# Moving the low-part weight split of the gate-round tiles from GpSimd to the Vector engine in the PEER expert phase

A Trainium2 kernel in raw Bass, reviewed for correctness before it was run.

## The reference

~~~python
import jax, jax.numpy as jnp
from jax import lax
import numpy as np
D_MODEL = 1024
BATCH = 1
SEQ = 512
DEPTH = 1
MIX_WIDTH = D_MODEL
A_HEADS = 4
A_WIDTH = MIX_WIDTH // 2
A_HEAD_DIM = A_WIDTH // A_HEADS
CHUNK = 128
B_WIDTH = MIX_WIDTH - A_WIDTH
CONV_WIDTH = 3
IN_WIDTH = 2 * A_WIDTH + 3 * B_WIDTH
MEM_LEN = 256
X_HEADS = 4
X_HEAD_DIM = D_MODEL // X_HEADS
PEER_HEADS = 8
N_KEYS = 128
N_EXPERTS = N_KEYS * N_KEYS
PEER_TOPK = 16
D_KEY = 256
HALF_KEY = D_KEY // 2
PEER_BLOCK = 128
LN_EPS = 1e-5
DN_ALPHA = (2 * DEPTH) ** 0.25
DN_BETA = (8 * DEPTH) ** -0.25
kernel_name = "hybrid_sgu_shortconv_xattn_peer_deepnorm"
def _layernorm(x, g, b):
    xf = x.astype(jnp.float32)
    mu = jnp.mean(xf, axis=-1, keepdims=True)
    var = jnp.mean(jnp.square(xf - mu), axis=-1, keepdims=True)
    y = (xf - mu) * lax.rsqrt(var + LN_EPS) * g.astype(jnp.float32) + b.astype(jnp.float32)
    return y.astype(x.dtype)
def _gelu(x):
    return jax.nn.gelu(x, approximate=False)
def _hybrid_mixer(x, w_in, b_in, sgu_g, sgu_b, w_spatial, b_spatial, conv_w, w_out):
    bsz, seq, _ = x.shape
    z = jnp.einsum('bsd,de->bse', x, w_in) + b_in
    u_a, v_a, h_b, gate_b, gate_c = jnp.split(
        z, [A_WIDTH, 2 * A_WIDTH, 2 * A_WIDTH + B_WIDTH, 2 * A_WIDTH + 2 * B_WIDTH], axis=-1)
    u_a = _gelu(u_a)
    v_a = _gelu(v_a).reshape(bsz, seq // CHUNK, CHUNK, A_HEADS, A_HEAD_DIM)
    v_a = _layernorm(v_a, sgu_g, sgu_b)
    causal = jnp.tril(jnp.ones((CHUNK, CHUNK), dtype=bool))
    ws = jnp.where(causal[None], w_spatial, 0.0)
    mixed = jnp.einsum('hts,bcshd->bcthd', ws, v_a) + b_spatial.T[:, :, None]
    y_a = u_a * mixed.reshape(bsz, seq, A_WIDTH)
    zc = gate_c * h_b
    conv = lax.conv_general_dilated(
        zc, conv_w, window_strides=(1,), padding=((CONV_WIDTH - 1, 0),),
        dimension_numbers=('NWC', 'WIO', 'NWC'), feature_group_count=B_WIDTH)
    y_b = gate_b * conv
    y = jnp.concatenate([y_a, y_b], axis=-1)
    return jnp.einsum('bse,ed->bsd', y, w_out)
def _cross_attention(x, mem, w_q, w_kv, w_o):
    bsz, seq, _ = x.shape
    q = jnp.einsum('bsd,de->bse', x, w_q).reshape(bsz, seq, X_HEADS, X_HEAD_DIM)
    kv = jnp.einsum('bmd,de->bme', mem, w_kv).reshape(bsz, mem.shape[1], 2, X_HEADS, X_HEAD_DIM)
    k, v = kv[:, :, 0], kv[:, :, 1]
    scores = jnp.einsum('bshk,bmhk->bhsm', q, k).astype(jnp.float32) * (X_HEAD_DIM ** -0.5)
    p = jax.nn.softmax(scores, axis=-1).astype(x.dtype)
    o = jnp.einsum('bhsm,bmhk->bshk', p, v).reshape(bsz, seq, D_MODEL)
    return jnp.einsum('bsd,de->bse', o, w_o)
def _peer(x, w_query, sub_keys, w_down, w_up):
    bsz, seq, _ = x.shape
    n_tok = bsz * seq
    xt = x.reshape(n_tok, D_MODEL)
    q = jnp.einsum('td,de->te', xt, w_query).reshape(n_tok, PEER_HEADS, 2, HALF_KEY)
    sc = jnp.einsum('thpk,hpnk->thpn', q, sub_keys).astype(jnp.float32)
    va, ia = lax.top_k(sc[:, :, 0], PEER_TOPK)
    vb, ib = lax.top_k(sc[:, :, 1], PEER_TOPK)
    cand = (va[..., :, None] + vb[..., None, :]).reshape(n_tok, PEER_HEADS, PEER_TOPK * PEER_TOPK)
    top, flat = lax.top_k(cand, PEER_TOPK)
    expert = (jnp.take_along_axis(ia, flat // PEER_TOPK, axis=-1) * N_KEYS
              + jnp.take_along_axis(ib, flat % PEER_TOPK, axis=-1))
    gate = jax.nn.softmax(top, axis=-1).astype(x.dtype)
    n_blk = n_tok // PEER_BLOCK
    hk = PEER_HEADS * PEER_TOPK
    expert = expert.reshape(n_blk, PEER_BLOCK, hk)
    gate = gate.reshape(n_blk, PEER_BLOCK, hk)
    def block(args):
        xb, eb, gb = args
        act = _gelu(jnp.einsum('tkd,td->tk', w_down[eb], xb))
        return jnp.einsum('tk,tkd->td', gb * act, w_up[eb])
    out = lax.map(block, (xt.reshape(n_blk, PEER_BLOCK, D_MODEL), expert, gate))
    return out.reshape(bsz, seq, D_MODEL)
def _normal(k, shape, scale):
    return jax.random.normal(k, shape, jnp.float32) * scale
def setup_inputs(seed: int = 0) -> dict:
    key = jax.random.key(seed)
    ks = jax.random.split(key, 24)
    L, D = DEPTH, D_MODEL
    return {
        "x": _normal(ks[0], (BATCH, SEQ, D), 1.0),
        "mem": _normal(ks[1], (BATCH, MEM_LEN, D), 1.0),
        "w_in": _normal(ks[2], (L, D, IN_WIDTH), D ** -0.5),
        "b_in": _normal(ks[3], (L, IN_WIDTH), 0.02),
        "sgu_g": 1.0 + _normal(ks[4], (L, A_HEADS, A_HEAD_DIM), 0.02),
        "sgu_b": _normal(ks[5], (L, A_HEADS, A_HEAD_DIM), 0.02),
        "w_spatial": _normal(ks[6], (L, A_HEADS, CHUNK, CHUNK), CHUNK ** -0.5),
        "b_spatial": 1.0 + _normal(ks[7], (L, A_HEADS, CHUNK), 0.02),
        "conv_w": _normal(ks[8], (L, CONV_WIDTH, 1, B_WIDTH), CONV_WIDTH ** -0.5),
        "w_mix_out": _normal(ks[9], (L, MIX_WIDTH, D), MIX_WIDTH ** -0.5 * DN_BETA),
        "ln1_g": 1.0 + _normal(ks[10], (L, D), 0.02),
        "ln1_b": _normal(ks[11], (L, D), 0.02),
        "w_xq": _normal(ks[12], (L, D, D), D ** -0.5),
        "w_xkv": jnp.concatenate([_normal(ks[13], (L, D, D), D ** -0.5),
                                  _normal(ks[14], (L, D, D), D ** -0.5 * DN_BETA)], axis=-1),
        "w_xo": _normal(ks[15], (L, D, D), D ** -0.5 * DN_BETA),
        "ln2_g": 1.0 + _normal(ks[16], (L, D), 0.02),
        "ln2_b": _normal(ks[17], (L, D), 0.02),
        "w_pq": _normal(ks[18], (L, D, PEER_HEADS * D_KEY), D ** -0.5),
        "sub_keys": _normal(ks[19], (L, PEER_HEADS, 2, N_KEYS, HALF_KEY), HALF_KEY ** -0.5),
        "w_down": _normal(ks[20], (L, N_EXPERTS, D), D ** -0.5),
        "w_up": _normal(ks[21], (L, N_EXPERTS, D), DN_BETA),
        "ln3_g": 1.0 + _normal(ks[22], (L, D), 0.02),
        "ln3_b": _normal(ks[23], (L, D), 0.02),
    }
def reference(x, mem, w_in, b_in, sgu_g, sgu_b, w_spatial, b_spatial, conv_w, w_mix_out,
              ln1_g, ln1_b, w_xq, w_xkv, w_xo, ln2_g, ln2_b, w_pq, sub_keys, w_down, w_up,
              ln3_g, ln3_b):
    for l in range(DEPTH):
        h = _hybrid_mixer(x, w_in[l], b_in[l], sgu_g[l], sgu_b[l], w_spatial[l], b_spatial[l],
                          conv_w[l], w_mix_out[l])
        x = _layernorm(DN_ALPHA * x + h, ln1_g[l], ln1_b[l])
        h = _cross_attention(x, mem, w_xq[l], w_xkv[l], w_xo[l])
        x = _layernorm(DN_ALPHA * x + h, ln2_g[l], ln2_b[l])
        h = _peer(x, w_pq[l], sub_keys[l], w_down[l], w_up[l])
        x = _layernorm(DN_ALPHA * x + h, ln3_g[l], ln3_b[l])
    return x
_drawn_inputs = setup_inputs
def setup_inputs(seed=0):
    import zlib
    import numpy as np
    out = dict(_drawn_inputs(seed))
    spreads = {}
    factors = {'sgu_g': 3.437, 'sgu_b': 3.823, 'b_spatial': 3.081, 'ln3_g': 2.823, 'ln3_b': 2.91}
    for name, (base, spread) in spreads.items():
        noise = np.random.default_rng([zlib.crc32(name.encode()), seed]).standard_normal(out[name].shape)
        drawn = base * np.exp(spread * noise) if base else spread * noise
        out[name] = __import__('jax').numpy.asarray(drawn.astype(out[name].dtype))
    for name, factor in factors.items():
        out[name] = (out[name] * factor).astype(out[name].dtype)
    return out
~~~

## The kernel before

This version passed the check below.

Parts that the change does not touch are left out, as marked.

~~~python
import concourse.bass as bass
from concourse import mybir
from contextlib import ExitStack
from itertools import accumulate
F32 = mybir.dt.float32
F32R = mybir.dt.float32r
BF16 = mybir.dt.bfloat16
F16 = mybir.dt.float16
U32 = mybir.dt.uint32
ALU = mybir.AluOpType
ACT = mybir.ActivationFunctionType
AX = mybir.AxisListType
P = 128
D = 1024
S = 512
M = 256
KC = D // P
TB = S // P
MB = M // P
AH = 4
XH = 4
XD = D // XH
PH = 8
NK = 128
NS = 2 * PH
TOPK = 16
EPS = 1e-5
ALPHA = 2.0 ** 0.25
HALF = D // 2
NEG = -3.0e38
U_K, U_VA, U_CONV, U_UA, U_MIX, U_V, U_XQ, U_XO, FRONT_UNITS = 0, 8, 12, 24, 28, 36, 44, 52, 60
LN1_ORDER = (2, 3, 0, 1)
RING = 4
X_UNIT = 6
class Count:
    def __init__(self, sem):
        self.sem, self.n = sem, 0
    def up(self, ins):
        ins.then_inc(self.sem, 1)
        self.n += 1
        return self.n
def held(eng, sem, value, passed):
    eng.wait_ge(sem, value)
    eng.sem_inc(passed, 1)
class Ring:
    def __init__(self, nc, ctx, name, t, units):
        self.nc, self.units, self.raw, self.w_hi, self.w_lo = nc, units, t["raw"], t["w_hi"], t["w_lo"]
        self.raw_full = [ctx.enter_context(nc.semaphore(f"{name}_raw_full{i}")) for i in range(RING)]
        self.hi_done = ctx.enter_context(nc.semaphore(f"{name}_hi_done"))
        self.split_done = ctx.enter_context(nc.semaphore(f"{name}_split_done"))
    def load_first(self, sp, s):
        sp.dma_start(self.raw[:, s, :], self.units[s]).then_inc(self.raw_full[s], 16)
    def high_first(self, act, s):
        act.wait_ge(self.raw_full[s], 16)
        self.nc.scalar.activation(self.w_hi[:, s, :], self.raw[:, s, :], ACT.Copy).then_inc(self.hi_done, 1)
    def low_first(self, pool, s):
        pool.wait_ge(self.hi_done, s + 1)
        self.nc.gpsimd.tensor_tensor(self.w_lo[:, s, :], self.raw[:, s, :], self.w_hi[:, s, :].bitcast(F32),
                                     ALU.subtract).then_inc(self.split_done, 1)
def front_block(nc, t, units, ring, next_ring):
    b_hi, b_lo, ps, ident = t["b_hi"], t["b_lo"], t["ps"], t["ident"]
    ctx = ExitStack()
    with ctx:
        def sb(name, shape, dt=F32):
            return ctx.enter_context(nc.sbuf_tensor(name, shape, dt))
        def sem(name):
            return ctx.enter_context(nc.semaphore(name))
        raw, w_hi, w_lo, raw_full, hi_done, split_done = (
            ring.raw, ring.w_hi, ring.w_lo, ring.raw_full, ring.hi_done, ring.split_done)
        xt_raw = sb("xt_raw", [P, KC, S])
        xres = sb("xres", [P, TB, D])
# ... lines 72 to 127 left out
        def _(sp):
# ... lines 129 to 132 left out
            for u in range(1, 2 * RING):
                if u >= RING:
                    sp.wait_ge(split_done, u + 1 - RING)
                if u == X_UNIT:
                    sp.dma_start(xt_raw[:], t["x_t"]).then_inc(x_full, 16)
                sp.dma_start(raw[:, u % RING, :], units[u]).then_inc(raw_full[u % RING], 16)
            with sp.Fori(2, FRONT_UNITS // RING) as r:
                for s in range(RING):
                    sp.wait_ge(split_done, RING * r + (s + 1 - RING))
                    sp.dma_start(raw[:, s, :], units[bass.ds(RING * r + s, 1)].rearrange("o p n -> (o p) n")
                                 ).then_inc(raw_full[s], 16)
# ... lines 144 to 146 left out
            for s in range(RING):
                sp.wait_ge(split_done, FRONT_UNITS + (s + 1 - RING))
                next_ring.load_first(sp, s)
            sp.wait_ge(x2_ready, TB)
            sp.dma_start(t["x2_d"].rearrange("b p d -> p b d"), xres[:]).then_inc(t["x2_stored"], 16)
        @block.gpsimd
        def _(pool):
            def split_low(r, s):
                u = RING * r + s
                held(pool, hi_done, u + 1, passed_pool)
                nc.gpsimd.tensor_tensor(w_lo[:, s, :], raw[:, s, :], w_hi[:, s, :].bitcast(F32),
                                        ALU.subtract).then_inc(split_done, 1)
            with pool.Fori(0, U_VA // RING) as r:
                for s in range(RING):
                    split_low(r, s)
            pool.wait_ge(par_full, 16 * 8)
            nc.gpsimd.affine_select(out=wst[:], in_=wst[:], pattern=[[0, AH], [1, P]], compare_op=ALU.is_ge,
                                    fill=0.0, base=0, channel_multiplier=-1).then_inc(ws_ready, 1)
            with pool.Fori(U_VA // RING, FRONT_UNITS // RING) as r:
                for s in range(RING):
                    split_low(r, s)
            for s in range(RING):
                pool.wait_ge(unit_done, FRONT_UNITS + (s + 1 - RING))
                next_ring.low_first(pool, s)
        @block.scalar
        def _(act):
            highs = iter(range(FRONT_UNITS))
            def high_parts(until):
                for u in highs:
# ... lines 176 to 180 left out
                    if u + 1 == until:
                        return
            high_parts(1)
            for i in range(2):
# ... lines 185 to 267 left out
        def _(pe):
            def mm3(out, l_hi, l_lo, r_hi, r_lo, start, stop):
                nc.tensor.matmul(out, l_hi, r_hi, start=start, stop=False)
                nc.tensor.matmul(out, l_hi, r_lo, start=False, stop=False)
                return nc.tensor.matmul(out, l_lo, r_hi, start=False, stop=stop)
            def by_token(u0, n, banks, x_hi_, x_lo_, order, first=0, part_ready=None, blockwise=False):
                def part(i, b):
                    k, s = (first + i) % n, (u0 + i) % RING
                    for h in range(2):
                        c, tk = slice(h * HALF, (h + 1) * HALF), slice(b * P, (b + 1) * P)
                        last = mm3(ps[:, banks + 2 * b + h, :], x_hi_[:, k, tk], x_lo_[:, k, tk],
                                   w_hi[:, s, c], w_lo[:, s, c], i == 0, i == n - 1)
                    return last
                def ready(i):
                    pe.wait_ge(split_done, u0 + i + 1)
                    if part_ready is not None:
                        pe.wait_ge(part_ready, i + 1)
                whole = n - 3 if blockwise else n
# ... lines 286 to 307 left out
            def by_channel(u, bank, x_hi_, x_lo_, tokens=S, halves=None):
                pe.wait_ge(split_done, u + 1)
                s = u % RING
                for k in range(KC):
                    if halves is not None and k % (KC // 2) == 0:
                        pe.wait_ge(halves, 2 * k // KC + 1)
                    c = slice(k * P, (k + 1) * P)
# ... lines 315 to 321 left out
            for u in range(4):
                pe.wait_ge(split_done, U_VA + u + 1)
                s = (U_VA + u) % RING
                for i in range(2):
# ... lines 326 to 409 left out
        def _(dve):
# ... lines 411 to 427 left out
            def layer_norm(u0, full, turn, ready, order, in_bank=(), after=lambda b: None):
                def banks(b):
                    return ps[:, 2 * b:2 * b + 2, :]
                def wide(x):
                    return x.rearrange("p (i c) -> p i c", i=2)
                def statistics(b, ready):
                    dve.wait_ge(res_added, ready)
# ... lines 435 to 613 left out
PAIRS = 64
PAIR_ROWS = ((0, 1, 16, 0), (1, 4, 8, 16), (4, 8, 4, 40), (8, 16, 1, 56))
# ... lines 616 to 698 left out
def score_parts(nc, ctx, t, units, ring, next_ring, room):
    b_hi, b_lo, ps = t["b_hi"], t["b_lo"], t["ps"]
    def sem(name):
        return ctx.enter_context(nc.semaphore(name))
    raw, w_hi, w_lo, raw_full, hi_done, split_done = (
        ring.raw, ring.w_hi, ring.w_lo, ring.raw_full, ring.hi_done, ring.split_done)
    sizes = (RING * S, NS * NK, RING * S, TB * NK, RING * TB * TOPK, RING * TB * TOPK)
    ends = list(accumulate(sizes))
# ... lines 707 to 717 left out
    def scores_sp(sp):
        sp.wait_ge(t["x2_stored"], 16)
        sp.dma_start(skt, t["skt"]).then_inc(skt_full, 16)
        with sp.Fori(1, rounds) as r:
            for s in range(RING):
                sp.wait_ge(split_done, RING * r + (s + 1 - RING))
                sp.dma_start(raw[:, s, :], units[bass.ds(RING * r + s, 1)].rearrange("o p n -> (o p) n")
                             ).then_inc(raw_full[s], 16)
        for s in range(RING):
            sp.wait_ge(split_done, NS + (s + 1 - RING))
            next_ring.load_first(sp, s)
        for s in range(RING):
            sp.wait_ge(next_ring.split_done, s + 1)
            sp.dma_start(raw[:, s, :], next_ring.units[RING + s]).then_inc(next_ring.raw_full[s], 16)
    def scores_pool(pool):
        def split_low(r, s):
            u = RING * r + s
            held(pool, hi_done, u + 1, passed_pool)
            nc.gpsimd.tensor_tensor(w_lo[:, s, :], raw[:, s, :], w_hi[:, s, :].bitcast(F32),
                                    ALU.subtract).then_inc(split_done, 1)
        with pool.Fori(1, rounds) as r:
            for s in range(RING):
                split_low(r, s)
        for s in range(RING):
            pool.wait_ge(unit_done, NS + (s + 1 - RING))
            next_ring.low_first(pool, s)
    def scores_pe(pe):
        def queries(r, s):
            u = RING * r + s
            pe.wait_ge(split_done, u + 1)
            for k in range(KC):
                c = slice(k * P, (k + 1) * P)
# ... lines 750 to 753 left out
        def scores(r, s, first=False):
            u = RING * r + s
            pe.wait_ge(qs_ready, u + 1)
            if not first:
                pe.wait_ge(sc_ready, u - (RING - 1))
            for b in range(TB):
# ... lines 760 to 778 left out
        for s in range(RING):
            pe.wait_ge(next_ring.split_done, s + 1)
            pe.wait_ge(qs_ready, NS + (s + 1 - RING))
            down_tile(nc, t, next_ring, s).then_inc(t["down_done"], 1)
    def scores_act(act):
# ... lines 784 to 788 left out
        def queries_out(r, s, first):
            u = RING * r + s
            act.wait_ge(unit_done, u + 1)
            if not first:
                act.wait_ge(ss_done, u - (RING - 1))
            nc.scalar.activation(qs[:, s, :], ps[:, s, :], ACT.Copy).then_inc(qs_ready, 1)
# ... lines 795 to 804 left out
    def scores_dve(dve):
# ... lines 806 to 808 left out
        with dve.Fori(0, rounds) as r:
# ... lines 810 to 823 left out
            done()
    return sc_ready, scores_sp, scores_pool, scores_pe, scores_act, scores_dve
DB = TB - 1
DT = DB * P
GB = TB - 1
HK = PH * TOPK
TILES = NK
RT = 8
RJ = 2
HT = RT // 2
GSCALE = 2.0 ** 15
W4 = RING
ACTS = 4
ROWS = 4
LEAD = 11
BLOCK_TILES = 32
CHOICE_TILES = 16
EXP_TILE = 6
TURN_TILE = 14
SPLIT_TILE = 120
ROUNDS = P // RT
PIECES = 16
HS = 5
GG = 4
KEPT = DB - 1
PB = NK // PIECES
XB = 6
PICK_BANK = 5
def down_tile(nc, t, ring, s):
    out, b_hi, b_lo = t["ps"][:, s, 0:DT], t["b_hi"], t["b_lo"]
    for c in range(KC):
# ... lines 855 to 857 left out
        last = nc.tensor.matmul(out, ring.w_lo[:, s, w], b_hi[:, c, 0:DT], start=False, stop=c == KC - 1)
    return last
CHOICE_DOTS = 10
BLOCK_DOTS = tuple(range(1, 17)) + (16,) + tuple(range(17, 31)) + (31, 31, 31)
def dot_steps():
    steps = []
    for b in range(DB):
        steps += [LEAD + BLOCK_TILES * b + i for i in BLOCK_DOTS]
    first = LEAD + BLOCK_TILES * DB
    left = HK - len(steps)
    return steps + [first + i * (TILES - first) // left for i in range(left)]
def peer_block(nc, t, units, out, query_ring, ring):
    b_hi, b_lo, ps, ident = t["b_hi"], t["b_lo"], t["ps"], t["ident"]
    ctx = ExitStack()
    with ctx:
        def sb(name, shape, dt=F32):
            return ctx.enter_context(nc.sbuf_tensor(name, shape, dt))
        def sem(name):
            return ctx.enter_context(nc.semaphore(name))
        raw, w_hi, w_lo, raw_full, hi_done, split_done = (
            ring.raw, ring.w_hi, ring.w_lo, ring.raw_full, ring.hi_done, ring.split_done)
        act_t = sb("act_t", [P, ACTS, DT])
        gmat = sb("gmat", [P, NK, P])
# ... lines 881 to 890 left out
             "flat": sb("flat", [P, PH, TOPK], U32), "fi": fi,
             "fif": sb("fif", [P, 2, PH, TOPK]), "ab": sb("ab", [P, 2, PH, TOPK]),
             "ex": sb("ex", [P, PH, TOPK]), "gsum": sb("gsum", [P, PH]), "iota": sb("iota", [P, P])}
        gate_h = sb("gate_h", [P, PH, TOPK], F16)
        k["place"] = ps[:, PICK_BANK, 0:2 * HK].rearrange("p (s h i) -> p s h i", s=2, h=PH)
        k["keys"] = ps[:, PICK_BANK, 2 * HK:4 * HK].rearrange("p (h s i) -> p h s i", s=2, h=PH)
        cols = sb("cols", [P, 4, P], F16)
        rows = sb("rows", [P, ROWS, D])
        expert, gate, dn = t["expert"], t["gate"], t["dn"]
        ef = gparts[:, 2].rearrange("p h k -> p (h k)")
        coef = gparts[:, 0].rearrange("p h k -> p (h k)")
        bst, mv, vc, sd = sb("bst3", [P, 2 * TB, 6]), sb("mv3", [P, TB, 2]), sb("vc3", [P, TB]), sb("sd3", [P, TB])
        rc, nt = sb("rc3", [P, TB]), sb("nt3", [P, 2, TB])
        xb_in = b_hi[:, :, DT:].bitcast(F32)
        xb = ps[:, XB:XB + 2, :]
        acc = ps[:, XB:XB + 2, :]
        h_t = c0[:].rearrange("p h c -> p (h c)")[:, 0:HS * DT].rearrange("p (s j) -> p s j", s=HS)
        gate_u = [x[:].rearrange("p b s i -> p (b s i)").rearrange("p (b u j) -> p b u j", b=KEPT, u=GG)
                  for x in (t["v16"], t["i16"])]
        flat_g = gmat[:].rearrange("p b j -> p (b j)")
        xres = flat_g[:, 0:TB * D].rearrange("p (b d) -> p b d", b=TB)
        lng, lnb = flat_g[:, TB * D:TB * D + D], flat_g[:, TB * D + D:TB * D + 2 * D]
        late_tiles = (TB + 2) * D // P
        def h_slot(of, s):
            return of[:, DB * (s % 2):DB * (s % 2) + DB, DT:] if s < 2 else of[:, DB * (s % 2):DB * (s % 2) + DB, 0:P]
        tile_done = t["down_done"]
        gelu_done = sem("gelu3_done")
        act_stored = [sem(f"act_stored{i}") for i in range(ACTS)]
        exp_in, exp_out = sem("exp_in"), sem("exp_out")
        k["exp_in"] = exp_in
        const_full, xb_ready = sem("const_full"), sem("xb_ready")
        experts_ready, row_free = sem("experts_ready"), sem("row3_free")
        row_full = [sem(f"row3_full{i}") for i in range(ROWS)]
        picks_ready, picks_turned, cols_ready = sem("picks_ready"), sem("picks_turned"), sem("cols_ready")
        eq_step, gb_step, gb_ready, half_done, half_free = (
            sem("eq_step"), sem("gb_step"), sem("gb_ready"), sem("half_done"), sem("half_free"))
        gate_stored = sem("gate_stored")
        act_full = [sem(f"act_full{i}") for i in range(HS)]
        gate_full = [sem(f"gate_full{i}") for i in range(2)]
        h_ready, h_hi_done, h_split = sem("h_ready"), sem("h_hi_done"), sem("h_split")
        coef_done, x2_full, ln_full = sem("coef_done"), sem("x2_full"), sem("ln3_full")
        xb_full = sem("xb_full")
        block_done, res_added = sem("block4_done"), sem("res4_added")
        var_ready, sd_ready, res_ready, out_done = sem("var4_ready"), sem("sd4_ready"), sem("res_ready"), sem("out_done")
        dve_step = sem("dve3_step")
        sc_ready, scores_sp, scores_pool, scores_pe, scores_act, scores_dve = score_parts(
            nc, ctx, t, units, query_ring, ring, flat_g[:, 0:8192])
        block = ctx.enter_context(nc.Block())
        dots = dot_steps()
        tail = LEAD + BLOCK_TILES * DB
        def asked(step):
            in_rounds = step < tail and (step - LEAD) % BLOCK_TILES >= CHOICE_TILES
            return max(LEAD, step + (2 if in_rounds else 1))
        gathers = [asked(dots[m - ROWS]) if m >= ROWS else LEAD for m in range(HK)]
        halves = 2 * ROUNDS
        @block.sync
        def _(sp):
            scores_sp(sp)
            def load(u):
                sp.wait_ge(split_done, u - W4 + 1)
                src = t["down_t"][u] if u < TILES else t["up_t"][u - TILES]
                sp.dma_start(raw[:, u % W4, :], src).then_inc(raw_full[u % W4], 16)
            def load_act(j):
                if j >= HS:
                    sp.wait_ge(h_split, j - HS + 1)
                sp.wait_ge(act_stored[j % ACTS], 16 * (j // ACTS) + 16)
                sp.dma_start(h_t[:, j % HS, :], t["act_d"][j]).then_inc(act_full[j % HS], 16)
            def load_gates(g):
                if g >= 2:
                    sp.wait_ge(h_ready, 2 * GG * (g - 1))
                sp.dma_start(gate_u[g % 2], t["gate_d"][:, :, g * GG * P:(g + 1) * GG * P].rearrange(
                    "b a (u j) -> a b u j", u=GG)).then_inc(gate_full[g % 2], 16)
            sp.dma_start(k["iota"][:], t["iota"].partition_broadcast(P)).then_inc(const_full, 16)
            sp.dma_start(xb_in, t["x2_d"][GB].rearrange("p (c j) -> p c j", c=KC)).then_inc(xb_full, 16)
            for u in range(TILES):
                sp.wait_ge(gelu_done, u + 1)
                sp.dma_start(t["act_d"][u], act_t[:, u % ACTS, :]).then_inc(act_stored[u % ACTS], 16)
                load(u + 2 * W4)
                if u == TILES - 24:
                    sp.wait_ge(picks_ready, DB)
                    sp.wait_ge(gate_stored, 16 * PIECES * KEPT)
                    load_gates(0)
                    load_gates(1)
                    for j in range(HS):
                        load_act(j)
            for j in range(HS, 2 * W4):
                load_act(j)
            load_gates(2)
            for j in range(TILES - 2 * W4):
                load(TILES + j + 2 * W4)
                load_act(j + 2 * W4)
                if j % GG == GG - 1 and j // GG + 3 < TILES // GG:
                    load_gates(j // GG + 3)
                if j == TILES - 16:
                    sp.wait_ge(h_ready, 2 * late_tiles)
                    sp.dma_start(xres[:, 0:DB, :], t["x2_d"][0:DB].rearrange("b p d -> p b d")).then_inc(x2_full, 16)
                    sp.dma_start(lng, t["ln3_g"].partition_broadcast(P)).then_inc(ln_full, 16)
                    sp.dma_start(lnb, t["ln3_b"].partition_broadcast(P)).then_inc(ln_full, 16)
            for b in range(TB):
                sp.wait_ge(res_ready, b + 1)
                sp.dma_start(out[0, b * P:(b + 1) * P, :], xres[:, b, :]).then_inc(out_done, 16)
            sp.wait_ge(out_done, 16 * TB)
        @block.gpsimd
        def _(pool):
            scores_pool(pool)
            def split_low(u):
                s = u % W4
                pool.wait_ge(hi_done, u + 1)
                nc.gpsimd.tensor_tensor(w_lo[:, s, :], raw[:, s, :], w_hi[:, s, :].bitcast(F32),
                                        ALU.subtract).then_inc(split_done, 1)
            def gather(r):
                j, m = r % ROWS, r % HK
                if r >= ROWS:
                    pool.wait_ge(row_free, r - ROWS + 1)
                nc.gpsimd.indirect_dma_start(rows[:, j, :], None, t["w_down"] if r < HK else t["w_up"],
                                             bass.IndirectOffsetOnAxis(ap=expert[:, m:m + 1], axis=0)
                                             ).then_inc(row_full[j], 16)
            for u in range(TILES):
                if 0 < u < SPLIT_TILE:
                    split_low(u + W4 - 1)
                if u == LEAD:
                    pool.wait_ge(experts_ready, 1)
                for m in range(HK):
                    if min(gathers[m], TILES - 1) == u:
                        gather(m)
            for j in range(TILES):
                if j == 0:
                    for m in range(ROWS - 1):
                        gather(HK + m)
                if j + ROWS - 1 < HK:
                    gather(HK + ROWS - 1 + j)
        @block.scalar
        def _(act):
            scores_act(act)
            def high_part(u):
                act.wait_ge(raw_full[u % W4], 16 * (u // W4) + 16)
                act.wait_ge(tile_done, u - W4 + 1)
                nc.scalar.activation(w_hi[:, u % W4, :], raw[:, u % W4, :], ACT.Copy).then_inc(hi_done, 1)
            def gelu(u):
                act.wait_ge(tile_done, u + 1)
                if u >= ACTS:
                    act.wait_ge(act_stored[u % ACTS], 16 * (u // ACTS))
                nc.scalar.activation(act_t[:, u % ACTS, :], ps[:, u % W4, 0:DT], ACT.Gelu).then_inc(gelu_done, 1)
            def exponent(i):
                act.wait_ge(exp_in, i)
                nc.scalar.activation(k["ex"][:], k["ex"][:], ACT.Exp).then_inc(exp_out, 1)
            def gate_out(b, rho):
                for i in range(2):
                    act.wait_ge(half_done, halves * b + 2 * rho + i + 1)
                    c = slice(RT * rho + HT * i, RT * rho + HT * i + HT)
                    nc.scalar.activation(gmat[:, :, c].rearrange("p b j -> p j b"),
                                         ps[:, 4 + i, :].rearrange("p (j b) -> p j b", j=HT),
                                         ACT.Copy).then_inc(half_free, 1)
            def store_piece(b, i):
                if i == 0:
                    act.wait_ge(half_free, halves * (b + 1))
                act.dma_start(t["gate_d"][b, :, PB * i * P:(PB * i + PB) * P],
                              gmat[:, PB * i:PB * i + PB, :].rearrange("p b j -> p (b j)")).then_inc(gate_stored, 16)
            def h_high(j):
                act.wait_ge(h_ready, 2 * j + 2)
                if j >= 2:
                    act.wait_ge(tile_done, TILES + max(0, j - W4 + 1))
                nc.scalar.activation(h_slot(b_hi, j % W4), h_t[:, j % HS, :].rearrange("p (b j) -> p b j", b=DB),
                                     ACT.Copy).then_inc(h_hi_done, 1)
            for u in range(TILES):
                gelu(u)
                high_part(u + W4)
                b, i = divmod(u - LEAD, BLOCK_TILES)
                if u == W4 - 1:
                    act.wait_ge(xb_full, 16)
                    act.wait_ge(sc_ready, NS)
                    nc.scalar.activation(xb.rearrange("p i (c j) -> p (i c) j", j=P), xb_in, ACT.Copy
                                         ).then_inc(xb_ready, 1)
                if u == EXP_TILE - 1:
                    exponent(1)
                if u >= LEAD and b < DB and i == EXP_TILE:
                    exponent(b + 2)
                if u >= LEAD and b < DB and i >= CHOICE_TILES:
                    if b and i == CHOICE_TILES:
                        act.wait_ge(gate_stored, 16 * PIECES * b)
                    gate_out(b, i - CHOICE_TILES)
                if u >= LEAD + BLOCK_TILES and b < DB and i < PIECES // 2:
                    store_piece(b - 1, 2 * i)
                    store_piece(b - 1, 2 * i + 1)
# ... lines 1075 to 1088 left out
        def _(pe):
# ... lines 1090 to 1112 left out
            for u in range(W4, TILES):
                b, i = divmod(u - LEAD, BLOCK_TILES)
                if u >= LEAD and b < DB and i == TURN_TILE:
                    turn_picks(b)
                pe.wait_ge(split_done, u + 1)
                pe.wait_ge(gelu_done, u - W4 + 1)
                down_tile(nc, t, ring, u % W4).then_inc(tile_done, 1)
                if u >= LEAD and b < DB and i >= CHOICE_TILES:
                    gate_round(b, i - CHOICE_TILES)
            pe.wait_ge(half_free, halves * DB)
            for j in range(TILES):
                s = (TILES + j) % W4
                pe.wait_ge(split_done, TILES + j + 1)
                pe.wait_ge(h_split, j + 1)
                if j == 0:
                    pe.wait_ge(gelu_done, TILES)
                hh, hl = h_slot(b_hi, j % W4), h_slot(b_lo, j % W4)
                for b in range(DB):
                    for h in range(2):
# ... lines 1132 to 1135 left out
                        last = nc.tensor.matmul(o, hl[:, b, :], w_hi[:, s, c], start=False, stop=j == TILES - 1)
                    if j == TILES - 1 and b < DB - 1:
                        last.then_inc(block_done, 1)
                last.then_inc(tile_done, 1)
        @block.vector
        def _(dve):
# ... lines 1142 to 1166 left out
            def low(j):
                dve.wait_ge(h_hi_done, j + 1)
                nc.vector.tensor_tensor(h_slot(b_lo, j % W4), h_t[:, j % HS, :].rearrange("p (b j) -> p b j", b=DB),
                                        h_slot(b_hi, j % W4).bitcast(F32), ALU.subtract).then_inc(h_split, 1)
            def split_low(u):
                s = u % W4
                dve.wait_ge(hi_done, u + 1)
                nc.vector.tensor_tensor(w_lo[:, s, :], raw[:, s, :], w_hi[:, s, :].bitcast(F32),
                                        ALU.subtract).then_inc(split_done, 1)
            def row(j):
                r = HK + j
                dve.wait_ge(row_full[r % ROWS], 16 * (r // ROWS) + 16)
                dve.wait_ge(row_free, r)
                nc.vector.scalar_tensor_tensor(out=acc, in0=rows[:, r % ROWS, :].rearrange("p (i c) -> p i c", i=2),
                                               scalar=coef[:, j:j + 1], in1=acc, op0=ALU.mult, op1=ALU.add
                                               ).then_inc(row_free, 1)
            def split_low(u):
                s = u % W4
                dve.wait_ge(hi_done, u + 1)
                nc.vector.tensor_tensor(w_lo[:, s, :], raw[:, s, :], w_hi[:, s, :].bitcast(F32),
                                        ALU.subtract).then_inc(split_done, 1)
            made = [0]
            dve.wait_ge(const_full, 16)
            top_experts(nc, step, done, k, GB, lambda: None, lambda: None)
            step(nc.vector.scalar_tensor_tensor(out=ef, in0=k["ab"][:, 0].rearrange("p h k -> p (h k)"),
                                                scalar=float(NK), in1=k["ab"][:, 1].rearrange("p h k -> p (h k)"),
                                                op0=ALU.mult, op1=ALU.add))
            done()
            nc.vector.tensor_copy(expert[:], ef).then_inc(experts_ready, 1)
            dve.wait_ge(exp_out, 1)
            gates(nc, step, done, k, gate[:])
            step(nc.vector.tensor_copy(numbers[:], k["iota"][:].unsqueeze(2).broadcast_to([P, P, RJ])))
            done()
            dve.wait_ge(xb_ready, 1)
            for b in range(DB):
                if b:
                    dve.wait_ge(half_done, halves * b)
                first = made[0]
                top_experts(nc, step, done, k, b, lambda: dots_until(made[0] + 1),
                            lambda: dve.wait_ge(half_free, halves * b) if b else None)
                dve.wait_ge(exp_out, b + 2)
                gates(nc, step, done, k, gparts[:, 0])
                done()
                step(nc.vector.tensor_scalar(gparts[:, 0], gparts[:, 0], GSCALE, None, ALU.mult))
                done()
                step(nc.vector.tensor_copy(gate_h[:], gparts[:, 0]))
                done()
                step(nc.vector.tensor_copy(gparts[:, 1], gate_h[:]))
                done()
                nc.vector.tensor_tensor(gparts[:, 2], gparts[:, 0], gparts[:, 1], ALU.subtract).then_inc(picks_ready, 1)
                dots_until(first + CHOICE_DOTS + 2)
                dve.wait_ge(picks_turned, b + 1)
                nc.vector.tensor_copy(cols[:], ps[:, 4, :].rearrange("p (i j) -> p i j", i=4)).then_inc(cols_ready, 1)
                dve.wait_ge(cols_ready, b + 1)
                for i in range(ROUNDS):
                    rho = ROUNDS * b + i
                    q = rho % 2
                    if rho >= 2:
                        dve.wait_ge(half_done, 2 * rho - 2)
                    tok = slice(RT * i, RT * i + RT)
                    of = [cols[:, j, tok].rearrange("p (g j) -> p g j", j=RJ).unsqueeze(2).broadcast_to(
                        [P, RT // RJ, P, RJ]) for j in range(4)]
                    many = numbers[:].unsqueeze(1).broadcast_to([P, RT // RJ, P, RJ])
                    nc.vector.tensor_tensor(eq_b[:], many, of[1], ALU.is_equal).then_inc(eq_step, 1)
                    nc.vector.tensor_tensor(eq_a[:, q], many, of[0], ALU.is_equal).then_inc(eq_step, 1)
                    dve.wait_ge(eq_step, 2 * rho + 1)
                    nc.vector.tensor_tensor(gb[:, q, 0], eq_b[:], of[2], ALU.mult).then_inc(gb_step, 1)
                    nc.vector.tensor_tensor(gb[:, q, 1], eq_b[:], of[3], ALU.mult).then_inc(gb_step, 1)
                    dve.wait_ge(eq_step, 2 * rho + 2)
                    dve.wait_ge(gb_step, 2 * rho + 2)
                    dve.sem_inc(gb_ready, 1)
                    dots_until(made[0] + (4 if i == 1 else 1))
                dots_until(first + len(BLOCK_DOTS))
            for u in range(tail, TILES):
                dots_until(sum(t0 <= u for t0 in dots))
                if u == SPLIT_TILE - 4:
                    dve.wait_ge(half_free, halves * DB)
                    for j in range(3):
                        product(j)
                if u == SPLIT_TILE:
                    dve.wait_ge(split_done, SPLIT_TILE + W4 - 1)
                if u >= SPLIT_TILE:
                    split_low(u + W4 - 1)
                if u == TILES - 5:
                    low(0)
                    low(1)
            dve.wait_ge(row_free, HK)
            step(nc.vector.tensor_scalar(acc, xb, ALPHA, None, ALU.mult))
            dve.wait_ge(coef_done, 1)
            step(nc.vector.tensor_tensor(coef, coef, gate[:].rearrange("p h k -> p (h k)"), ALU.mult))
            done()
            for j in range(TILES):
                if j + 3 < TILES:
                    product(j + 3)
                if j + 2 < TILES:
                    low(j + 2)
                if j < TILES - W4 + 1:
                    split_low(TILES + W4 - 1 + j)
                row(j)
            def statistics(b, of):
                for h in range(2):
                    step(nc.vector.bn_stats(bst[:, 2 * b + h, :], of(h)))
            dve.wait_ge(row_free, 2 * HK)
            statistics(GB, lambda h: ps[:, XB + h, :])
            dve.wait_ge(x2_full, 16)
            for b in range(DB):
                if b < DB - 1:
                    dve.wait_ge(block_done, b + 1)
                else:
                    dve.wait_ge(tile_done, 2 * TILES)
                for h in range(2):
                    c = slice(h * HALF, (h + 1) * HALF)
                    nc.vector.scalar_tensor_tensor(out=xres[:, b, c], in0=xres[:, b, c], scalar=ALPHA,
                                                   in1=ps[:, 2 * b + h, :], op0=ALU.mult, op1=ALU.add
                                                   ).then_inc(res_added, 1)
                if b:
                    dve.wait_ge(res_added, 2 * b)
                    statistics(b - 1, lambda h: xres[:, b - 1, h * HALF:(h + 1) * HALF])
            dve.wait_ge(res_added, 2 * DB)
            statistics(DB - 1, lambda h: xres[:, DB - 1, h * HALF:(h + 1) * HALF])
            dve.wait_ge(ln_full, 32)
            done()
            for b in range(TB):
                step(nc.vector.bn_aggr(mv[:, b, :], bst[:, 2 * b:2 * b + 2, :]))
            done()
            nc.vector.tensor_scalar(vc[:], mv[:, :, 1], EPS, None, ALU.add).then_inc(var_ready, 1)
            dve.wait_ge(sd_ready, 1)
# ... lines 1294 to 1311 left out
def build(nc, ins, out):
    ctx = ExitStack()
    with ctx:
        def sb(name, shape, dt=F32):
            return ctx.enter_context(nc.sbuf_tensor(name, shape, dt))
        t = dict(ins)
        t["x2_d"] = nc.dram_tensor("x2_d", (TB, P, D), F32, kind="Internal").ap()
        t["act_d"] = nc.dram_tensor("act_d", (TILES, P, DT), F32, kind="Internal").ap()
        t["gate_d"] = nc.dram_tensor("gate_d", (KEPT, P, TILES * P), F32, kind="Internal").ap()
        t["ident"] = sb("ident", [P, P])
        t["expert"], t["gate"], t["dn"] = sb("expert", [P, HK], U32), sb("gate", [P, PH, TOPK]), sb("dn", [P, HK])
        t["ps"] = ctx.enter_context(nc.psum_tensor("ps", [P, 8, HALF], F32))
        t["raw"], t["w_hi"], t["w_lo"] = (sb("raw", [P, RING, D]), sb("w_hi", [P, RING, D], F32R),
                                          sb("w_lo", [P, RING, D], F32R))
        t["x2_stored"], t["down_done"] = (ctx.enter_context(nc.semaphore(name)) for name in ("x2_stored", "down_done"))
# ... lines 1327 to 1334 left out
def layout(x, mem, w_in, b_in, sgu_g, sgu_b, w_spatial, b_spatial, conv_w, w_mix_out, ln1_g, ln1_b, w_xq, w_xkv,
# ... lines 1336 to 1338 left out
    def by_rows(w):
        return w.reshape(-1, P, D)
    def by_columns(w):
        return w.reshape(KC, P, -1, P).transpose(2, 1, 0, 3).reshape(-1, P, D)
    w = w_in[0]
    a = D // 2
# ... lines 1345 to 1348 left out
    units = np.concatenate([by_columns(w_xkv[0][:, :D]), va, conv, by_columns(w[:, :a]), mix[KC // 2:], mix[:KC // 2],
                            by_rows(w_xkv[0][:, D:]), by_columns(w_xq[0]), by_rows(w_xo[0]), by_columns(w_pq[0])])
    return {
        "units": units,
        "mem_t": c(mem[0].T.reshape(KC, P, M).transpose(1, 0, 2)),
# ... lines 1354 to 1368 left out
def kernel(**inputs):
# ... lines 1370 to 1374 left out
    ins = {k[3:]: nc.dram_tensor(k, v.shape, mybir.dt.from_np(v.dtype), kind="ExternalInput").ap()
           for k, v in arrays.items()}
    out = nc.dram_tensor("out", (1, S, D), F32, kind="ExternalOutput").ap()
    build(nc, ins, out)
    r = run_bass_kernel_spmd(nc, [arrays], core_ids=[0])
    return r.results[0]["out"]
~~~

## The change

In the PEER down pass, each weight tile is split into a high part (ScalarE) and a low part, and until now GpSimd computed nearly every low part. The change gives the 16 tiles of each block's gate rounds to the Vector engine, one `split_low` per round, so GpSimd only issues row gathers during those tiles. The ranges alternate between the two engines, and each handover waits on `split_done`, so the shared counter still names tiles in order. Loads, high parts and matmuls keep their existing waits.

~~~diff
--- before.py
+++ after.py
@@ -942,8 +942,10 @@
             in_rounds = step < tail and (step - LEAD) % BLOCK_TILES >= CHOICE_TILES
             return max(LEAD, step + (2 if in_rounds else 1))
         gathers = [asked(dots[m - ROWS]) if m >= ROWS else LEAD for m in range(HK)]
         halves = 2 * ROUNDS
+        def in_rounds(u):
+            return LEAD <= u < tail and (u - LEAD) % BLOCK_TILES >= CHOICE_TILES
         @block.sync
         def _(sp):
             scores_sp(sp)
             def load(u):
@@ -1005,9 +1007,11 @@
                 nc.gpsimd.indirect_dma_start(rows[:, j, :], None, t["w_down"] if r < HK else t["w_up"],
                                              bass.IndirectOffsetOnAxis(ap=expert[:, m:m + 1], axis=0)
                                              ).then_inc(row_full[j], 16)
             for u in range(TILES):
-                if 0 < u < SPLIT_TILE:
+                if 0 < u < SPLIT_TILE and not in_rounds(u):
+                    if in_rounds(u - 1):
+                        pool.wait_ge(split_done, u + W4 - 1)
                     split_low(u + W4 - 1)
                 if u == LEAD:
                     pool.wait_ge(experts_ready, 1)
                 for m in range(HK):
@@ -1234,8 +1238,12 @@
                     nc.vector.tensor_tensor(gb[:, q, 1], eq_b[:], of[3], ALU.mult).then_inc(gb_step, 1)
                     dve.wait_ge(eq_step, 2 * rho + 2)
                     dve.wait_ge(gb_step, 2 * rho + 2)
                     dve.sem_inc(gb_ready, 1)
+                    u = LEAD + BLOCK_TILES * b + CHOICE_TILES + i
+                    if i == 0:
+                        dve.wait_ge(split_done, u + W4 - 1)
+                    split_low(u + W4 - 1)
                     dots_until(made[0] + (4 if i == 1 else 1))
                 dots_until(first + len(BLOCK_DOTS))
             for u in range(tail, TILES):
                 dots_until(sum(t0 <= u for t0 in dots))
~~~

## The check

The check is the build for the chip, then a run in the instruction-level simulator with its race detector on. The run must end, and the outputs must be finite and agree with the reference within bounds. The ways it can end:

A. it passes
B. a data race: two accesses to the same memory (SBUF, PSUM or DRAM) that nothing orders, a PSUM bank conflict among them
C. a semaphore race: a wait that different increments can meet, or an increment or clear that is not ordered with a wait and can change what the wait sees
D. deadlock or hang: instructions wait on each other for ever, whether the build finds the cycle, the simulator stops, or the run times out
E. NaN or inf turns up in an output or on the way
F. wrong values: finite, but they differ from the reference by more than the check allows
G. a read of memory that was never written or still holds another tile's data, or an access out of bounds
H. the build refuses the kernel: no space, an operand or instruction that the hardware rules do not allow, or a check of the builder such as low-precision accumulation
I. the chip stops the program with an error

## The review, before the run

**Tile ranges and counts.** `in_rounds(u)` holds for u = 27–42, 59–74 and 91–106. `low_first` leaves `split_done` at 4, and Pool at step u makes unit u+3, raising it to u+4.
- Pool makes units 4–29, 46–61, 78–93 and 110–122.
- DVE makes 30–45, 62–77, 94–109 and 123 onward.
- Every unit is made exactly once.
- The handover values are right: DVE waits for 30, 62, 94; Pool waits for 46, 78, 110; the old tail wait is still 123.

**Semaphore order.** Each handover wait covers all of the other engine's increments, so no count can be met by a mixture. Safe.

**Buffers.**
- `w_lo[:, s]`: `split_low` waits on `hi_done`. ScalarE's `high_part` waited `tile_done, u - W4 + 1`, so PE has finished with the old tile. Safe on either engine.
- `raw[:, s]`: SP's `load` waits on `split_done`. Safe.
- `w_hi[:, s]`: rewritten only after `tile_done`, and PE's tile waited on `split_done`. Safe.

**Operands, numerics, names.** The same fp32 subtract into float32r already runs on DVE in the tail. Both inputs start at partition 0. The local `in_rounds` in `asked` does not collide with the new function.

**Steady state of the rounds.** DVE's split in round i needs `high_part(u+3)`, hence tile u-1, hence gate round i-2. All of these precede round i, so there is no cycle.

**Leaving the rounds.** Before its last split in block 0, DVE needs row 29, gathered at Pool step 38. The block's last row, 33, is gathered at step 42. Both come before Pool's wait at step 43. Safe.

**Entering the rounds.** This place deserves the least trust. In round 0 of block 0, DVE executes `dve.wait_ge(split_done, u + W4 - 1)` with u = 27, so it waits for 30. The 30th increment is Pool's `split_low(29)` at u = 26. Pool runs in order, so it must first issue every gather of step 25.

Which gather is that?
- `BLOCK_DOTS[12]` is 13, so `dots[12]` is 24.
- Offset 13 is below `CHOICE_TILES`, so `asked(24)` is 25 and `gathers[16]` = 25.
- `gather(16)` runs `pool.wait_ge(row_free, r - ROWS + 1)`, a wait for 13. That means dots 0–12 are consumed.

How many dots has DVE done by then? Before the rounds it reaches `dots_until(first + CHOICE_DOTS + 2)`, which is 12 with `first` = 0. The thirteenth dot is in round 0's `dots_until(made[0] + (4 if i == 1 else 1))`, which now stands behind the new wait and split.

So Pool has done `split_low(28)`, leaving `split_done` at 29, and waits for `row_free` 13 with the counter at 12. DVE waits for `split_done` 30 and cannot reach the dot that would raise `row_free`. Only Pool can make the 30th increment and only DVE can make the 13th, so this is a cycle.

The old version escaped because DVE's round 0 did not depend on Pool's splits. Dot 12 needed only row 12, gathered at step 21, so DVE went on to release Pool.

The one escape is in left-out code: `top_experts` could call its dot callback more than 12 times, so that `made` already exceeds 12. The name `CHOICE_DOTS = 10`, and the tally 12 + 1 + 4 = 17 matching the 17 entries of `BLOCK_DOTS` up to 16, argue against it. Moving the DVE split behind round 0's dots would free `gather(16)`. The following splits would need the same check against the gather steps.

Chances: A 0.13, B 0.02, C 0.03, D 0.79, E 0.005, F 0.01, G 0.005, H 0.005, I 0.005.
Forecast: D

## The result

The version deadlocked.

~~~text
DeadlockException: Deadlock detected!
simulate(): machine quiescent with 7 timeline(s) still parked — deadlock:
  core 0 I-14622: parked on SemWait { wait: SyncWait { sync_type: semaphore, id: 119, ant_name: Some("down_split_done"), wait_mode: sem_ge_imm, wait_value: Some(30), wait_reg: None }, receive_overhead_ns: 11 }
  core 0 I-2791: parked on SemWait { wait: SyncWait { sync_type: semaphore, id: 119, ant_name: Some("down_split_done"), wait_mode: sem_ge_imm, wait_value: Some(30), wait_reg: None }, receive_overhead_ns: 0 }
  core 0 I-4052: parked on SemWait { wait: SyncWait { sync_type: semaphore, id: 181, ant_name: Some("row3_free"), wait_mode: sem_ge_imm, wait_value: Some(13), wait_reg: None }, receive_overhead_ns: 8 }
  core 0 I-5390: parked on SemWait { wait: SyncWait { sync_type: semaphore, id: 192, ant_name: Some("half_done"), wait_mode: sem_ge_imm, wait_value: Some(3), wait_reg: None }, receive_overhead_ns: 8 }
  core 0 I-5392: parked on DeviceAcquire { device: Engine { engine: Activation, component: WAIT_STAGE }, role: OTHER, parts: DeviceParts { mask: 65535, mode: 0 } }
  core 0 I-5394: parked on DeviceAcquire { device: Engine { engine: Activation, component: WAIT_STAGE }, role: OTHER, parts: DeviceParts { mask: 65535, mode: 0 } }
  core 0 I-8180: parked on SemWait { wait: SyncWait { sync_type: semaphore, id: 191, ant_name: Some("gb_ready"), wait_mode: sem_ge_imm, wait_value: Some(2), wait_reg: None }, receive_overhead_ns: 12 }
  Core 0: DVE waits for PL, PL waits for DVE.
  The program has branches, so an instruction said to be still to come may never run.
  Core 0: DVE is stuck at I-14622 (EventSemaphore, just before kernel.py:1190): down_split_done (Sem119) is 29 and must be >= 30. PL I-4055 (TensorTensor, kernel.py:1001) would add 1, but comes 2 instructions after I-4052, where PL is stuck; 226 more instructions would add to it.
  Core 0: PL is stuck at I-4052 (RegisterMove, just before kernel.py:1007): row3_free (Sem181) is 12 and must be >= 13. DVE I-14625 (TensorScalarPtr, kernel.py:1155) would add 1, but comes 2 instructions after I-14622, where DVE is stuck; 243 more instructions would add to it.
  Core 0: PE is stuck at I-8180 (EventSemaphore, just before kernel.py:1112): gb_ready (Sem191) is 1 and must be >= 2. DVE I-14633 (EventSemaphore, just before kernel.py:1190) would add 1, but comes 7 instructions after I-14622, where DVE is stuck; 46 more instructions would add to it.
[cut]
~~~

## The repair

A later version passed the same check. Against the failing version:

~~~diff
--- before.py
+++ after.py
@@ -1233,23 +1233,23 @@
                     many = numbers[:].unsqueeze(1).broadcast_to([P, RT // RJ, P, RJ])
                     nc.vector.tensor_tensor(eq_b[:], many, of[1], ALU.is_equal).then_inc(eq_step, 1)
                     nc.vector.tensor_tensor(eq_a[:, q], many, of[0], ALU.is_equal).then_inc(eq_step, 1)
                     dve.wait_ge(eq_step, 2 * rho + 1)
                     nc.vector.tensor_tensor(gb[:, q, 0], eq_b[:], of[2], ALU.mult).then_inc(gb_step, 1)
                     nc.vector.tensor_tensor(gb[:, q, 1], eq_b[:], of[3], ALU.mult).then_inc(gb_step, 1)
                     dve.wait_ge(eq_step, 2 * rho + 2)
                     dve.wait_ge(gb_step, 2 * rho + 2)
                     dve.sem_inc(gb_ready, 1)
+                    dots_until(made[0] + (4 if i == 1 else 1))
                     u = LEAD + BLOCK_TILES * b + CHOICE_TILES + i
                     if i == 0:
                         dve.wait_ge(split_done, u + W4 - 1)
                     split_low(u + W4 - 1)
-                    dots_until(made[0] + (4 if i == 1 else 1))
                 dots_until(first + len(BLOCK_DOTS))
             for u in range(tail, TILES):
                 dots_until(sum(t0 <= u for t0 in dots))
                 if u == SPLIT_TILE - 4:
                     dve.wait_ge(half_free, halves * DB)
                     for j in range(3):
                         product(j)
                 if u == SPLIT_TILE:
                     dve.wait_ge(split_done, SPLIT_TILE + W4 - 1)
~~~

## Which parts matter

Each of these was run through the same check:

- only the part of the repair at lines 1242 to 1242 (from `u = LEAD + BLOCK_TILES * b + CHOICE_TILES + i`) of the failing version: was refused by the build ("IndexError: slice (Some(128), Some(129), None) for dimension 1 is out of range [0, 128] for [128, 128] /   line 1144, in peer_block: @block.vector /   line 1242, in _: dots_until(made[0] + (4 if i == 1 else 1))")
- only the part of the repair at lines 1246 to 1246 (from `dots_until(made[0] + (4 if i == 1 else 1))`) of the failing version: deadlocked, as before

## Why

**The fault.** In the failing version the gate-round loop on DVE ends in this order: `dve.sem_inc(gb_ready, 1)`, then in round 0 `dve.wait_ge(split_done, u + W4 - 1)`, then `split_low(u + W4 - 1)`, and only then `dots_until(made[0] + (4 if i == 1 else 1))`. The dots raise `row_free`, and Pool's gathers wait for `row_free`. DVE therefore waits for Pool before doing something Pool needs in order to get there.

**DVE, block 0, round 0.**
- `u` is 11 + 0 + 16 + 0 = 27, so the wait is for `split_done` 30.
- Twelve dots are done, through `dots_until(first + CHOICE_DOTS + 2)` with `first` = 0. The tool confirms this: `row3_free` is 12.
- The thirteenth dot stands after the wait and after the split.

**Pool.**
- Step `u` makes unit u + 3 and leaves `split_done` at u + 4. Step 25 makes unit 28 and leaves 29.
- Step 25 then comes to `gather(16)`: `dots[12]` is 11 + 13 = 24, and `asked(24)` is 25.
- `gather(16)` runs `pool.wait_ge(row_free, r - ROWS + 1)`, a wait for 13.

In Pool's order the gather stands before the split. In DVE's order the wait for that split stands before the dot. Pool, stopped at the gather, holds back increment 30. DVE, stopped at its wait, holds back dot 13. The message gives exactly these values: `down_split_done` is 29 and must be 30, `row3_free` is 12 and must be 13.

**The other parked instructions follow from this.**
- PE waits for `gb_ready` 2, which DVE gives in its next round.
- Activation waits for `half_done` 3, which is the first half of `gate_out(0, 1)` and needs that PE round.
- I-2791 also waits for `split_done` 30. That fits SP's `load(33)`, though the printed text does not name its engine.

**Why the earlier version ran.** Its round 0 had no wait on Pool's splits. The thirteenth dot needs row 12, which Pool gathers in step 21, so DVE could make that dot and release `gather(16)`.

**The repair.** It moves `dots_until(...)` ahead of the wait and the split. The thirteenth dot raises `row_free` to 13, `gather(16)` goes out, and Pool reaches step 26 and its split. `split_done` becomes 30 and DVE continues. The next gather, 17, is also in step 26 but after that split, and the dots of round 1 release it. This breaks the cycle itself and does not merely silence the check.

**The parts.**
- By the order of the code, the insertion at line 1242 is what breaks the cycle; no run shows it by itself, since the build refused it. Alone, it leaves the old call as well, so every round takes its dots twice. By count that is 12 + 2 × 19 = 50 in a block, past 128 in the third, which agrees with the `IndexError` on slice 128 to 129.
- The removal at line 1246 alone deadlocked as before. It leaves none of the round's dots ahead of the wait and moves them later still.
- Both halves of the move are needed. The range test `in_rounds`, Pool's handover wait and the split arithmetic are unchanged by the repair.

Dropping DVE's wait would not be a cure. The thirtieth increment could then come from unit 30 while PE takes 30 to mean that unit 29 is ready (not run).

**Not settled.** The run stopped in block 0. By the same arithmetic block 1 would stop too: `gather(50)` falls in step 57 and waits for `row_free` 47, with 46 dots done, while DVE waits for `split_done` 62 (not run).

## On a chip

It would hang on a chip as well, because the cycle follows from the in-order instruction streams of DVE and Pool and from no timing. This rests on the code and on the Trainium skill's "Debugging Trainium Hangs", which lists semaphore waits that cannot be satisfied among the usual causes of a kernel hang. No chip run is shown.

## The review in hindsight

The review was right, and named the cycle with the values the tool later printed: `split_done` 29 against 30 and `row_free` 12 against 13. Two steps decided it. One was to ask what Pool must do before "The 30th increment is Pool's `split_low(29)` at u = 26", which led to `gather(16)` in step 25. The other was to count the dots made before the new wait and to see that the thirteenth "now stands behind the new wait and split".

The one doubt it kept, that the left-out `top_experts` might make more than 12 dots, was fairly marked, and the tool's count of 12 closed it. The move it suggested, the split behind the round's dots, is the repair that passed. There is no real flaw; it worked the cycle through for block 0 only and did not say that the later blocks repeat the pattern.

## What to carry to other kernels

When work moves from one in-order engine to another with a handover wait, list what the awaited engine still has to do before the awaited increment, including waits that belong to unrelated work such as buffer-free waits of gathers. Then check that each of those which depends on the waiting engine, directly or through other engines, is supplied by it before its own wait in program order. Count both semaphores at the first trip, where the handover happens; a steady state without a cycle proves nothing about it. When the cure is to move a call that advances a counter, move it and do not duplicate it: here the added call alone ran past the end of its columns.
